# First expert gather on the tensor engine: when its high-half matmuls may begin in the four token banks

A Trainium2 kernel in raw Bass, reviewed for correctness before it was run.

## The reference

~~~python
import math
import jax, jax.numpy as jnp
from jax import lax
import numpy as np
D_MODEL = 1024
BATCH = 1
SEQ = 256
DEPTH = 2
EPS = 1e-6
A_GROUPS = 4
A_GROUP_DIM = 128
A_CHUNK = 128
A_WIDTH = A_GROUPS * A_GROUP_DIM
B_WINDOWS = (2, 4, 8, 16)
B_GROUPS = 4
B_GROUP_DIM = 128
B_WIDTH = B_GROUPS * B_GROUP_DIM
C_HEADS = 8
C_HEAD = 64
C_WIDTH = C_HEADS * C_HEAD
C_DECAY_LORA = 64
C_AAA_LORA = 64
C_GATE_LORA = 128
C_LORA = C_DECAY_LORA + C_AAA_LORA + C_GATE_LORA
C_PROJ = 3 * C_WIDTH + C_LORA
C_GN_EPS = 64e-5
D_HEADS = 8
D_HEAD = 64
D_WIDTH = D_HEADS * D_HEAD
D_GROUPS = 2
D_STATE = 128
D_CONV = 4
D_CHUNK = 128
D_CONV_DIM = D_WIDTH + 2 * D_GROUPS * D_STATE
N_BRANCH = 4
BRANCH_WIDTH = 512
IN_SPLITS = (2 * A_WIDTH, B_WIDTH, C_PROJ, D_WIDTH, D_CONV_DIM, D_HEADS, N_BRANCH * D_MODEL)
IN_DIM = sum(IN_SPLITS)
D_FF = 3584
N_EXPERTS = 8
TOP_K = 2
N_DENSE = (DEPTH + 1) // 2
N_MOE = DEPTH // 2
kernel_name = 'hybrid_gated_4mixer_moe_trunk'
F32 = jnp.float32
def split_cols(z, sizes):
    out, start = [], 0
    for s in sizes:
        out.append(z[..., start:start + s])
        start += s
    return out
def rmsnorm(x, g):
    xf = x.astype(F32)
    y = xf * lax.rsqrt(jnp.mean(xf * xf, axis=-1, keepdims=True) + EPS)
    return (y * g).astype(x.dtype)
def token_shift(x):
    return jnp.pad(x, ((0, 0), (1, 0), (0, 0)))[:, :-1]
def causal_depthwise_conv(x, w, b):
    k_w, ch = w.shape
    y = lax.conv_general_dilated(x, w[:, None, :], window_strides=(1,), padding=[(k_w - 1, 0)],
                                 dimension_numbers=('NWC', 'WIO', 'NWC'), feature_group_count=ch)
    return y + b
def mixer_spatial_gating(uv, ln_g, ln_b, w_s, b_s):
    bsz, t_len, _ = uv.shape
    u, v = jnp.split(jax.nn.gelu(uv), 2, axis=-1)
    vf = v.astype(F32)
    mu = jnp.mean(vf, axis=-1, keepdims=True)
    var = jnp.mean(jnp.square(vf - mu), axis=-1, keepdims=True)
    v = ((vf - mu) * lax.rsqrt(var + EPS) * ln_g + ln_b).astype(uv.dtype)
    v = v.reshape(bsz, t_len // A_CHUNK, A_CHUNK, A_GROUPS, A_GROUP_DIM)
    causal = jnp.tril(jnp.ones((A_CHUNK, A_CHUNK), dtype=bool))
    w = jnp.where(causal, w_s, jnp.zeros_like(w_s))
    v = jnp.einsum('gts,bcsge->bctge', w, v) + b_s.T[None, None, :, :, None]
    return u * v.reshape(bsz, t_len, A_WIDTH)
def mixer_pool(p, w_pool, scale):
    bsz, t_len, _ = p.shape
    pf = p.astype(F32)
    cs = jnp.pad(jnp.cumsum(pf, axis=1), ((0, 0), (1, 0), (0, 0)))
    count = jnp.arange(1, t_len + 1, dtype=F32)[None, :, None]
    outs = []
    for gi, win in enumerate(B_WINDOWS):
        sl = slice(gi * B_GROUP_DIM, (gi + 1) * B_GROUP_DIM)
        c = cs[:, :, sl]
        hi = c[:, 1:]
        lo = jnp.pad(c[:, :t_len + 1 - win], ((0, 0), (win - 1, 0), (0, 0)))
        mean = (hi - lo) / jnp.minimum(count, float(win))
        outs.append(mean - pf[:, :, sl])
    pooled = jnp.stack(outs, axis=2).astype(p.dtype)
    y = jnp.einsum('btge,gef->btgf', pooled, w_pool).reshape(bsz, t_len, B_WIDTH)
    return y * scale
def rwkv7_step(state, inp):
    r_t, w_t, k_t, v_t, kk_t, b_t = inp
    s_kk = jnp.einsum('bhvk,bhk->bhv', state, kk_t)
    state = state * w_t[:, :, None, :] - s_kk[..., None] * b_t[:, :, None, :] + v_t[..., None] * k_t[:, :, None, :]
    return state, jnp.einsum('bhvk,bhk->bhv', state, r_t)
def mixer_rwkv7(zc, mix, w0, w2, a0, a2, g2, k_k, k_a, r_k, ln_g, ln_b):
    bsz, t_len, _ = zc.shape
    zc = zc + (token_shift(zc) - zc) * mix
    r, k, v, lw, la, lg = split_cols(zc, (C_WIDTH, C_WIDTH, C_WIDTH, C_DECAY_LORA, C_AAA_LORA, C_GATE_LORA))
    w_log = -jax.nn.softplus(-(w0 + jnp.tanh(lw) @ w2).astype(F32)) - 0.5
    decay = jnp.exp(-jnp.exp(w_log))
    a = jax.nn.sigmoid((a0 + la @ a2).astype(F32))
    g = jax.nn.sigmoid(lg) @ g2
    heads = lambda t: t.astype(F32).reshape(bsz, t_len, C_HEADS, C_HEAD)
    r, k, v, a, decay = heads(r), heads(k), heads(v), heads(a), heads(decay)
    kk = k * k_k.astype(F32).reshape(C_HEADS, C_HEAD)
    kk = kk / jnp.maximum(jnp.linalg.norm(kk, axis=-1, keepdims=True), 1e-12)
    k = k * (1.0 + (a - 1.0) * k_a.astype(F32).reshape(C_HEADS, C_HEAD))
    tm = lambda t: jnp.moveaxis(t, 1, 0)
    s0 = jnp.zeros((bsz, C_HEADS, C_HEAD, C_HEAD), F32)
    _, o = lax.scan(rwkv7_step, s0, (tm(r), tm(decay), tm(k), tm(v), tm(kk), tm(kk * a)))
    o = jnp.moveaxis(o, 0, 1)
    mu = jnp.mean(o, axis=-1, keepdims=True)
    var = jnp.mean(jnp.square(o - mu), axis=-1, keepdims=True)
    o = ((o - mu) * lax.rsqrt(var + C_GN_EPS)).reshape(bsz, t_len, C_WIDTH) * ln_g + ln_b
    bonus = jnp.sum(r * k * r_k.astype(F32), axis=-1, keepdims=True) * v
    o = o + bonus.reshape(bsz, t_len, C_WIDTH)
    return (o * g).astype(zc.dtype)
def ssd_chunked(xh, dt, a_head, bm, cm):
    bsz, t_len, n_h, p_dim = xh.shape
    nc, lc, ng, ne, ns = t_len // D_CHUNK, D_CHUNK, D_GROUPS, n_h // D_GROUPS, D_STATE
    xd = (xh * dt[..., None]).reshape(bsz, nc, lc, ng, ne, p_dim)
    a = (dt * a_head).reshape(bsz, nc, lc, ng, ne).transpose(0, 3, 4, 1, 2)
    bc = bm.reshape(bsz, nc, lc, ng, ns)
    cc = cm.reshape(bsz, nc, lc, ng, ns)
    a_cs = jnp.cumsum(a, axis=-1)
    causal = jnp.tril(jnp.ones((lc, lc), dtype=bool))
    seg = a_cs[..., :, None] - a_cs[..., None, :]
    decay_in = jnp.exp(jnp.where(causal, seg, -jnp.inf))
    cb = jnp.einsum('bclgn,bcsgn->bgcls', cc, bc)
    y_diag = jnp.einsum('bgcls,bgecls,bcsgep->bclgep', cb, decay_in, xd)
    decay_to_end = jnp.exp(a_cs[..., -1:] - a_cs)
    states = jnp.einsum('bclgn,bgecl,bclgep->cbgepn', bc, decay_to_end, xd)
    chunk_decay = jnp.exp(a_cs[..., -1]).transpose(3, 0, 1, 2)
    def carry_step(h, inp):
        s_c, d_c = inp
        return h * d_c[..., None, None] + s_c, h
    h0 = jnp.zeros(states.shape[1:], states.dtype)
    _, prev = lax.scan(carry_step, h0, (states, chunk_decay))
    y_off = jnp.einsum('bclgn,cbgepn,bgecl->bclgep', cc, prev, jnp.exp(a_cs))
    return (y_diag + y_off).reshape(bsz, t_len, n_h, p_dim)
def mixer_ssd(zg, xbc, dt_raw, conv_w, conv_b, dt_bias, a_log, d_skip, norm_g):
    bsz, t_len, _ = xbc.shape
    xbc = jax.nn.silu(causal_depthwise_conv(xbc, conv_w, conv_b))
    xs, bm, cm = split_cols(xbc, (D_WIDTH, D_GROUPS * D_STATE, D_GROUPS * D_STATE))
    xh = xs.astype(F32).reshape(bsz, t_len, D_HEADS, D_HEAD)
    dt = jax.nn.softplus(dt_raw.astype(F32) + dt_bias)
    a_head = -jnp.exp(a_log.astype(F32))
    y = ssd_chunked(xh, dt, a_head,
                    bm.astype(F32).reshape(bsz, t_len, D_GROUPS, D_STATE),
                    cm.astype(F32).reshape(bsz, t_len, D_GROUPS, D_STATE))
    y = y + d_skip[:, None] * xh
    y = y.reshape(bsz, t_len, D_WIDTH) * jax.nn.silu(zg.astype(F32))
    return rmsnorm(y, norm_g).astype(zg.dtype)
def swiglu(h, wg, wu, wd):
    return (jax.nn.silu(h @ wg) * (h @ wu)) @ wd
def moe_swiglu(h, router, wg, wu, wd):
    logits = jnp.einsum('btd,de->bte', h, router).astype(F32)
    top_v, top_i = lax.top_k(logits, TOP_K)
    probs = jax.nn.softmax(top_v, axis=-1)
    combine = jnp.sum(jax.nn.one_hot(top_i, N_EXPERTS, dtype=F32) * probs[..., None], axis=-2)
    out = jnp.zeros_like(h)
    for e in range(N_EXPERTS):
        out = out + swiglu(h, wg[e], wu[e], wd[e]) * combine[..., e:e + 1].astype(h.dtype)
    return out
def setup_inputs(seed: int = 0) -> dict:
    key = jax.random.key(seed)
    ks = iter(jax.random.split(key, 48))
    nrm = lambda shape, s: jax.random.normal(next(ks), shape, F32) * s
    L = DEPTH
    x = nrm((BATCH, SEQ, D_MODEL), 1.0)
    norm_mix_g = 1.0 + nrm((L, D_MODEL), 0.02)
    w_in = nrm((L, D_MODEL, IN_DIM), D_MODEL ** -0.5)
    a_ln_g = 1.0 + nrm((L, A_WIDTH), 0.02)
    a_ln_b = nrm((L, A_WIDTH), 0.02)
    a_w_s = nrm((L, A_GROUPS, A_CHUNK, A_CHUNK), A_CHUNK ** -0.5)
    a_b_s = 1.0 + nrm((L, A_GROUPS, A_CHUNK), 0.1)
    b_w_pool = nrm((L, B_GROUPS, B_GROUP_DIM, B_GROUP_DIM), B_GROUP_DIM ** -0.5)
    b_scale = 1.0 + nrm((L, B_WIDTH), 0.1)
    c_mix = jax.random.uniform(next(ks), (L, C_PROJ), F32)
    c_w0 = jax.random.uniform(next(ks), (L, C_WIDTH), F32, -6.5, -1.5)
    c_w2 = nrm((L, C_DECAY_LORA, C_WIDTH), 0.1)
    c_a0 = nrm((L, C_WIDTH), 0.1)
    c_a2 = nrm((L, C_AAA_LORA, C_WIDTH), 0.1)
    c_g2 = nrm((L, C_GATE_LORA, C_WIDTH), C_GATE_LORA ** -0.5)
    c_k_k = 0.85 + nrm((L, C_WIDTH), 0.02)
    c_k_a = 1.0 + nrm((L, C_WIDTH), 0.02)
    c_r_k = nrm((L, C_HEADS, C_HEAD), 0.1)
    c_ln_g = 1.0 + nrm((L, C_WIDTH), 0.02)
    c_ln_b = nrm((L, C_WIDTH), 0.02)
    d_conv_w = nrm((L, D_CONV, D_CONV_DIM), D_CONV ** -0.5)
    d_conv_b = nrm((L, D_CONV_DIM), 0.02)
    dt0 = jnp.exp(jax.random.uniform(next(ks), (L, D_HEADS), F32, math.log(1e-3), math.log(1e-1)))
    d_dt_bias = dt0 + jnp.log(-jnp.expm1(-dt0))
    d_a_log = jnp.log(jax.random.uniform(next(ks), (L, D_HEADS), F32, 1.0, 16.0))
    d_skip = 1.0 + nrm((L, D_HEADS), 0.1)
    d_norm_g = 1.0 + nrm((L, D_WIDTH), 0.02)
    w_branch = nrm((L, N_BRANCH, BRANCH_WIDTH, D_MODEL), BRANCH_WIDTH ** -0.5)
    w_out = nrm((L, D_MODEL, D_MODEL), D_MODEL ** -0.5)
    norm_ffn_g = 1.0 + nrm((L, D_MODEL), 0.02)
    ffn_w_gate = nrm((N_DENSE, D_MODEL, D_FF), D_MODEL ** -0.5)
    ffn_w_up = nrm((N_DENSE, D_MODEL, D_FF), D_MODEL ** -0.5)
    ffn_w_down = nrm((N_DENSE, D_FF, D_MODEL), D_FF ** -0.5)
    moe_router = nrm((N_MOE, D_MODEL, N_EXPERTS), D_MODEL ** -0.5)
    moe_w_gate = nrm((N_MOE, N_EXPERTS, D_MODEL, D_FF), D_MODEL ** -0.5)
    moe_w_up = nrm((N_MOE, N_EXPERTS, D_MODEL, D_FF), D_MODEL ** -0.5)
    moe_w_down = nrm((N_MOE, N_EXPERTS, D_FF, D_MODEL), D_FF ** -0.5)
    norm_final_g = 1.0 + nrm((D_MODEL,), 0.02)
    return {'x': x, 'norm_mix_g': norm_mix_g, 'w_in': w_in,
            'a_ln_g': a_ln_g, 'a_ln_b': a_ln_b, 'a_w_s': a_w_s, 'a_b_s': a_b_s,
            'b_w_pool': b_w_pool, 'b_scale': b_scale,
            'c_mix': c_mix, 'c_w0': c_w0, 'c_w2': c_w2, 'c_a0': c_a0, 'c_a2': c_a2, 'c_g2': c_g2,
            'c_k_k': c_k_k, 'c_k_a': c_k_a, 'c_r_k': c_r_k, 'c_ln_g': c_ln_g, 'c_ln_b': c_ln_b,
            'd_conv_w': d_conv_w, 'd_conv_b': d_conv_b, 'd_dt_bias': d_dt_bias, 'd_a_log': d_a_log,
            'd_skip': d_skip, 'd_norm_g': d_norm_g,
            'w_branch': w_branch, 'w_out': w_out, 'norm_ffn_g': norm_ffn_g,
            'ffn_w_gate': ffn_w_gate, 'ffn_w_up': ffn_w_up, 'ffn_w_down': ffn_w_down,
            'moe_router': moe_router, 'moe_w_gate': moe_w_gate, 'moe_w_up': moe_w_up, 'moe_w_down': moe_w_down,
            'norm_final_g': norm_final_g}
def reference(x, norm_mix_g, w_in, a_ln_g, a_ln_b, a_w_s, a_b_s, b_w_pool, b_scale,
              c_mix, c_w0, c_w2, c_a0, c_a2, c_g2, c_k_k, c_k_a, c_r_k, c_ln_g, c_ln_b,
              d_conv_w, d_conv_b, d_dt_bias, d_a_log, d_skip, d_norm_g,
              w_branch, w_out, norm_ffn_g, ffn_w_gate, ffn_w_up, ffn_w_down,
              moe_router, moe_w_gate, moe_w_up, moe_w_down, norm_final_g):
    bsz, t_len, _ = x.shape
    for l in range(DEPTH):
        h = rmsnorm(x, norm_mix_g[l])
        z = h @ w_in[l]
        z_a, z_b, z_c, z_dz, z_dxbc, z_ddt, z_g = split_cols(z, IN_SPLITS)
        y_a = mixer_spatial_gating(z_a, a_ln_g[l], a_ln_b[l], a_w_s[l], a_b_s[l])
        y_b = mixer_pool(z_b, b_w_pool[l], b_scale[l])
        y_c = mixer_rwkv7(z_c, c_mix[l], c_w0[l], c_w2[l], c_a0[l], c_a2[l], c_g2[l],
                          c_k_k[l], c_k_a[l], c_r_k[l], c_ln_g[l], c_ln_b[l])
        y_d = mixer_ssd(z_dz, z_dxbc, z_ddt, d_conv_w[l], d_conv_b[l], d_dt_bias[l],
                        d_a_log[l], d_skip[l], d_norm_g[l])
        branches = jnp.stack([y_a, y_b, y_c, y_d], axis=2)
        proj = jnp.einsum('btkc,kcd->btkd', branches, w_branch[l])
        gates = jax.nn.sigmoid(z_g.astype(F32)).reshape(bsz, t_len, N_BRANCH, D_MODEL).astype(x.dtype)
        merged = jnp.sum(gates * proj, axis=2)
        x = x + merged @ w_out[l]
        h = rmsnorm(x, norm_ffn_g[l])
        if l % 2 == 0:
            i = l // 2
            x = x + swiglu(h, ffn_w_gate[i], ffn_w_up[i], ffn_w_down[i])
        else:
            i = l // 2
            x = x + moe_swiglu(h, moe_router[i], moe_w_gate[i], moe_w_up[i], moe_w_down[i])
    return rmsnorm(x, norm_final_g)
_drawn_inputs = setup_inputs
def setup_inputs(seed=0):
    import zlib
    import numpy as np
    out = dict(_drawn_inputs(seed))
    spreads = {}
    factors = {'a_ln_g': 7.618,
     'a_ln_b': 19.559,
     'c_w2': 3.808,
     'c_k_k': 17.387,
     'c_k_a': 7.959,
     'c_ln_g': 13.368,
     'c_ln_b': 11.775,
     'norm_final_g': 7.176,
     'd_conv_b': 5.29,
     'd_norm_g': 5.83,
     'norm_ffn_g': 4.179}
    for name, (base, spread) in spreads.items():
        noise = np.random.default_rng([zlib.crc32(name.encode()), seed]).standard_normal(out[name].shape)
        drawn = base * np.exp(spread * noise) if base else spread * noise
        out[name] = __import__('jax').numpy.asarray(drawn.astype(out[name].dtype))
    for name, factor in factors.items():
        out[name] = (out[name] * factor).astype(out[name].dtype)
    return out
~~~

## The kernel before

This version failed with a data race:

~~~text
PsumBankConflict: PSUM bank conflict (core 0): PE WRITE(g2) and the earlier DVE READ(g2) both use PSUM bank 2, partitions 0-31, and nothing orders them: the earlier instruction is DVE instruction #936 and engine PE is only synchronized with DVE instructions through #935. Two engines may not access one 2048-byte PSUM bank within the same 32-partition quadrant at the same time, reads included and whether or not their bytes overlap (here partitions 0-127 on DVE and 0-127 on PE): the bank is one single-ported RAM per partition and the hardware does not arbitrate. On trn2 the NEFF runs to completion and NRT reports TRAINIUM_NC_ERROR_TYPE_PSUM_COLLISION (NRT_EXEC_COMPLETED_WITH_ERR, code 1004), a colliding read can return corrupted data and a colliding Activation or DVE write is mostly dropped; measured for every pairing of a PE write, an Activation read or write and a DVE read or write in one block, clean across quadrants and across banks. Order the two with a semaphore wait, or put them on different banks. (neuron-cc's scheduler fences such pairs, in a pass concourse does not run; Tile serializes the accesses to each PSUM bank.)
[cut]
~~~

Parts that the change does not touch are left out, as marked.

~~~python
from contextlib import ExitStack
import concourse.bass as bass
from concourse import mybir
F32 = mybir.dt.float32
F32R = mybir.dt.float32r
ALU = mybir.AluOpType
ACT = mybir.ActivationFunctionType
AX_X = mybir.AxisListType.X
P = 128
T = 256
D = 1024
DT = D // P
L = 2
NCH = T // P
FF = 3584
FT = FF // P
E = 8
H = 8
HEADS = [0, 2, 4, 6, 1, 3, 5, 7]
S_ORDER = [0, 4, 1, 5, 2, 6, 3, 7]
CT = 14
CAP = 96
BLK = 16
CW = BLK * P
RING = 6
EPS = 1e-6
GN_EPS = 64e-5
DECAY = 0.6065306597126334
FLOOR = 1e-24
Z_UNITS = [("zg", 0), ("zg", 1), ("xbc", 0), ("xbc", 1), ("xbc", 2), ("xbc", 3), ("v", 0), ("v", 1), ("u", 0), ("u", 1),
           ("b", 0), ("b", 1)] + [("c", i) for i in range(CT // 2)]
NZ = len(Z_UNITS)
NS = 11
N_SLOTS = 5
HALF = 1024
MERGE_ORDER = [0, 1, 3, 2]
STEPS = 8
N_MERGE = 3 * STEPS
MERGE_CHUNKS = [(_s, _u) for _s in range(STEPS - 2) for _u in range(3)] + [(6, 0), (6, 1), (7, 0), (7, 1), (6, 2), (7, 2)]
SIDE = [("cw", 8), ("ss", 4), ("bo", 8), ("sr", 4), ("kt", 4)]
# ... lines 41 to 46 left out
N_OUT = DT // 2
N_LATE = N_MERGE + N_OUT
N_MIX = NZ + N_LATE
N_GU = FT
N_DOWN = DT * FT // BLK
GROUPS = FF // 512
N_FFN = N_GU + N_DOWN
# ... lines 54 to 56 left out
N_CHUNKS = MOE0 + E * N_FFN
PP_LIST = [("norm_mix", 8), ("norm_ffn", 8), ("mix", 14), ("w0", 4), ("a0", 4), ("k_k", 4), ("k_a", 4), ("r_k", 4),
# ... lines 59 to 64 left out
NPP = _n
LEVELS = 6
CC_LIST = [("ones", T), ("eps", 1), ("gn_eps", 1), ("ident", P), ("heads", P), ("strict_up", P), ("incl_up", P), ("low2", P), ("up2", P),
           ("off", LEVELS * P), ("slots", CAP), ("slot", 1), ("count", 4 * T), ("reset", 4 * T), ("sel", H * P)]
EARLY = 16
# ... lines 70 to 73 left out
NCC = _n
N_KEPT = CC["count"]
WINDOWS = (2, 4, 8, 16)
SW_LIST = [("w_s", 512), ("pool", 512), ("w2a2", 512), ("g2", 512), ("dt", 64), ("router", 64)]
# ... lines 78 to 81 left out
NSW = _n
NREP = 3 * 512
M_USES = ([("norm1", 0), ("dt", 1), ("cb", 2), ("xt0", 3), ("xt1", 0), ("bt", 1), ("dtT", 2)]
# ... lines 85 to 105 left out
G_USES = [((u, i), n % 4) for n, (u, i) in enumerate(Z_UNITS)]
# ... lines 107 to 118 left out
M_PLAN, M_TOTAL = bank_plan(M_USES)
# ... lines 120 to 123 left out
SIDE_END = _n
G_PLAN, G_TOTAL = bank_plan(G_USES)
def trunk(nc, x_in, stream, pp_in, cc_in, sw_in, rep_in, out):
    with ExitStack() as ctx:
        def sb(name, shape):
            return ctx.enter_context(nc.sbuf_tensor(name, shape, F32))
        def sem(name):
            return ctx.enter_context(nc.semaphore(name))
# ... lines 132 to 134 left out
        h_high = ctx.enter_context(nc.sbuf_tensor("h_high", [P, DT, T], F32R))
# ... lines 136 to 151 left out
        gbank = [ctx.enter_context(nc.psum_tensor(f"g{i}", [P, 512], F32)) for i in range(4)]
        mbank = [ctx.enter_context(nc.psum_tensor(f"m{i}", [P, 512], F32)) for i in range(4)]
# ... lines 154 to 283 left out
        S = {n: sem(n) for n in (
# ... lines 285 to 287 left out
            "cum_ready e_ready kr_ready krsq ss_ready ss_sqrt rk_ready ab_ready x_ready "
            "s0_ready cent osq yc_ready gated b_done logits_top probs comb_ready xg_ready scale_ready chosen_ready htok_high_ready htok_low_ready slot_ready back_turned y_low_out rows_in rows_ready rows_turned crow_filled h_again "
            "out_ready counted htok_done flag_ready put_ready back_ready "
            "by_head_ready spread_ready sr_ready vr_ready reset_ready y_high_ready y_low_ready mg_high_ready mg_low_ready hg_filled weights_filled hg_high_ready hg_ready silu_tok hid_ready hid_turned eu_high_ready eu_ready y_ready zeroed back_filled back_drained h_split h_split_high gu_part").split()}
        flag = ctx.enter_context(nc.sbuf_tensor("flag", [P, 2], mybir.dt.int32))
# ... lines 293 to 385 left out
        def _(pe):
# ... lines 387 to 626 left out
                    for q in range(2):
                        m_free(pe, l, f"W{q}{c}")
                        for i in range(4):
                            slot = 4 * q + i
                            hd = HEADS[slot]
                            o = mb(f"W{q}{c}")[:, i * 64:(i + 1) * 64]
                            last = mm(o, sc[:, slot, 2, :], cv[:, c, hd * 64:(hd + 1) * 64], True, c == 0)
                            if c:
                                last = mm(o, ar[half(hd), hd // 2, c, 0, :], s0[half(hd), hd // 2, :], False, True)
                        fill(l, f"W{q}{c}", last)
                    side(f"U{c}")
                    for q in range(2):
                        m_done(pe, l, f"z{q}{LEVELS - 1}{c}")
                    m_done(pe, l, f"W0{c}")
                    m_done(pe, l, f"W1{c}")
                    m_free(pe, l, f"U{c}")
                    for slot, hd in enumerate(HEADS):
                        last = mm(mb(f"U{c}")[:, hd * 64:(hd + 1) * 64], zz[:, slot, :], wb[:, slot * 64:(slot + 1) * 64])
                    fill(l, f"U{c}", last)
                    side(f"O{c}")
                    m_done(pe, l, f"U{c}")
                    m_free(pe, l, f"O{c}")
                    for slot, hd in enumerate(HEADS):
                        o = mb(f"O{c}")[half(hd), (hd // 2) * P:(hd // 2 + 1) * P]
                        mm(o, cv[:, c, hd * 64:(hd + 1) * 64], sc[:, slot, 3, :], True, False)
                        last = mm(o, ub[:, hd * 64:(hd + 1) * 64], sc[:, slot, 1, :], False, c == 0)
                        if c:
                            last = mm(o, s0[half(hd), hd // 2, :], ar[half(hd), hd // 2, c, 1, :], False, True)
                    fill(l, f"O{c}", last)
                    if c == 0:
                        m_done(pe, l, "kt")
                        m_done(pe, l, "nt")
                        m_free(pe, l, "S")
                        for hd in range(H):
                            o = mb("S")[half(hd), (hd // 2) * 64:(hd // 2 + 1) * 64]
                            mm(o, kbt[:, 0, hd * 64:(hd + 1) * 64], cv[:, 0, hd * 64:(hd + 1) * 64], True, False)
                            last = mm(o, kbt[:, 1, hd * 64:(hd + 1) * 64], ub[:, hd * 64:(hd + 1) * 64], False, True)
                        fill(l, "S", last)
                side("mu")
                m_done(pe, l, "O1")
                two_banks(l, "mu", lambda j: heads, lambda j: oo[:, j, :])
                side("va")
                pe.wait_ge(S["osq"], l + 1)
                head_sums(l, "va", tiles(7696, 4))
                side("vr")
                pe.wait_ge(S["vr_ready"], l + 1)
                over_heads(l, "vr")
            ys = [yA, yB, yC, yD]
            def halves(l, m, b):
                pe.wait_ge(z_low_ready, 2 * (l * N_LATE + m) + b + 1)
                return half_slot(l, m, b), half_ring(ring_low, l, m, b)
            def merge_quarters(l, lo, hi):
                for n in range(lo, hi):
                    (step, unit), part = MERGE_CHUNKS[n // 4], n % 4
                    half, quarter = part // 2, part % 2
                    wh, wl = halves(l, n // 4, half)
                    if unit < 2:
                        if part == 0:
                            g_free(pe, l, ("gate", step, unit))
                        for k in range(4 * quarter, 4 * quarter + 4):
                            last = three(gb(("gate", step, unit))[:, half * T:(half + 1) * T], wh[:, quarter, k % 4, :], wl[:, quarter, k % 4, :],
                                         h_high[:, k, :], h_low[quarter][:, k % 4, :], k == 0, k == DT - 1)
                    else:
                        branch = MERGE_ORDER[step // 2]
                        if part == 0:
                            pe.wait_ge(S["y_low_ready"], 2 * (4 * l + step // 2 + 1))
                        if quarter == 0:
                            g_free(pe, l, ("pj", step, half))
                        for k in range(4):
                            last = three(gb(("pj", step, half))[:, quarter * T:(quarter + 1) * T], wh[:, quarter, k, :], wl[:, quarter, k, :],
                                         y_high[:, k, :], y_low[branch][:, k, :], k == 0, k == 3)
                    if quarter:
                        last.then_inc(chunks_used if half else half_used, 1)
            def merge(l):
                merge_quarters(l, SIDE_END, 12 * STEPS)
                for i, b in ((0, 0), (1, 0), (0, 1), (1, 1), (2, 0), (2, 1), (3, 0), (3, 1)):
                    wh, wl = halves(l, N_MERGE + i, b)
                    if b == 0:
                        g_free(pe, l, ("out", i))
                    for j in range(2):
                        for k in range(4):
                            kt = 4 * b + k
                            if i == 0 and j == 0 and k % 2 == 0:
                                pe.wait_ge(S["mg_low_ready"], 4 * l + kt // 2 + 1)
                            last = three(gb(("out", i))[:, j * T:(j + 1) * T], wh[:, j, k, :], wl[:, j, k, :],
                                         mg_high[:, kt, :], mg_low[kt // 2][:, kt % 2, :], kt == 0 and j == 0, kt == DT - 1)
                    last.then_inc(chunks_used if b else half_used, 1)
                    if l == 1 and (i, b) == (2, 1):
                        routed(0)
                        routed(1)
                    if l == 1 and (i, b) == (3, 0):
                        routed(2)
                        tokens(0)
            def routed(i):
                pe.wait_ge(sq_ready, 4 * (2 * L - 1) + i + 1)
                if i == 0:
                    m_free(pe, 1, "norm2")
                for c in range(NCH):
                    for k in (2 * i, 2 * i + 1):
                        last = mm(mbank[0][:, c * E:(c + 1) * E], sq[:, k, c * P:(c + 1) * P], ones[:, 0:E], c == 0 and k == 0, k == DT - 1)
                if i == 3:
                    fill(1, "norm2", last)
                else:
                    pe.wait_ge(m_drained[1], L * M_TOTAL[1])
                pe.wait_ge(S["xg_ready"], i + 1)
                for c in range(NCH):
                    for k in (2 * i, 2 * i + 1):
                        last = mm(mbank[1][:, c * E:(c + 1) * E], xg[:, k, c * P:(c + 1) * P],
                                  sw[:, SW["router"] + E * k:SW["router"] + E * (k + 1)], c == 0 and k == 0, k == DT - 1)
                if i == 3:
                    last.then_inc(m_filled[1], 1)
            def tokens(i):
                for c in range(NCH):
                    bank, n = G_PLAN[("out", 2 * i + c)]
                    pe.wait_ge(g_drained[bank], L * G_TOTAL[bank])
                for c in range(NCH):
                    for j in range(4):
                        last = pe.transpose(gbank[2 * i + c][:, j * P:(j + 1) * P], xg[:, 4 * i + j, c * P:(c + 1) * P], ident)
                    last.then_inc(S["htok_done"], 1)
            def norm_sum(l, stage, n):
                m_free(pe, l, stage)
                for j in range(DT):
                    if j % 2 == 0:
                        pe.wait_ge(sq_ready, 4 * n + j // 2 + 1)
                    last = mm(mb(stage)[:, 0:T], ones, sq[:, j, :], j == 0, j == DT - 1)
                fill(l, stage, last)
            def ffn_split():
                low = [ring_low[:, i, :].rearrange("p (b m) -> p b m", b=BLK) for i in range(RING)]
                high = [w_high[:, i, :].rearrange("p (b m) -> p b m", b=BLK) for i in range(2)]
                for s in range(FT):
                    pe.wait_ge(low_ready, NS + s + 1)
                    if s >= 4:
                        pe.wait_ge(ffn_drained, s - 3)
                    if s == 0:
                        both = [(k, j) for k in range(DT) for j in range(2)]
                    else:
                        both = [(k, j) for j in range(2) for k in range(DT)]
                    for k, j in both:
                        if s == 0 and j == 0 and k % 2 == 0:
                            pe.wait_ge(S["h_split"], 4 + k // 2 + 1)
                        last = three(gbank[s % 4][:, j * T:(j + 1) * T], high[s % 2][:, DT * j + k, :],
                                     low[(FFN0 + s) % RING][:, DT * j + k, :], h_high[:, k, :], h_low[k // 4][:, k % 4, :],
                                     k == 0 and (s > 0 or j == 0), k == DT - 1)
                    last.then_inc(chunks_used, 1)
                for k in range(FT - 2):
                    n = N_GU + k // 2
                    if k % 2 == 0:
                        pe.wait_ge(low_ready, NS + n + 1)
                    if k == 0 or k > FT - 4:
                        pe.wait_ge(ffn_drained, FT - 3 if k == 0 else k + 1)
                    for d in range(DT):
                        last = three(mbank[d // 2][:, (d % 2) * T:(d % 2 + 1) * T], high[n % 2][:, (k % 2) * DT + d, :],
                                     low[(FFN0 + n) % RING][:, (k % 2) * DT + d, :], gu_high[:, k, :], gu_low[:, k, :],
                                     k == 0 and d % 2 == 0, False)
                    if k % 2:
                        last.then_inc(chunks_used, 1)
                n = N_FFN - 1
                pe.wait_ge(low_ready, NS + n + 1)
                pe.wait_ge(ffn_drained, FT)
                for i in range(4):
                    for k in (FT - 2, FT - 1):
                        for j in range(2):
                            d = 2 * i + j
                            last = three(mbank[i][:, j * T:(j + 1) * T], high[n % 2][:, (k % 2) * DT + d, :],
                                         low[(FFN0 + n) % RING][:, (k % 2) * DT + d, :], gu_high[:, k, :], gu_low[:, k, :], False, k == FT - 1)
                    last.then_inc(ffn_pair if i < 3 else chunks_used, 1)
            def expert_chunk(e, n):
                slot = (N_CHUNKS + n) % RING
                pe.wait_ge(landed[slot], e * (16 * N_FFN // RING) + 16 * ((N_CHUNKS + n) // RING + 1))
                return ring[:, slot, :]
            def overflowed(e):
                done = e * (2 * GROUPS + 4) + (FT + 4)
                for n in range(N_GU):
                    w = expert_chunk(e, n).rearrange("p (k j m) -> p k j m", k=4, j=4)
                    if n % 4 == 0:
                        pe.wait_ge(ffn_drained, done + 2 * (n // 4))
                    up, half_k = n % 4 // 2, n % 2
                    for k in range(4):
                        for j in range(4):
                            last = mm(gbank[2 * up + j // 2][:, (j % 2) * T:(j % 2 + 1) * T], w[:, k, j, :], h[:, 4 * half_k + k, :],
                                      half_k == 0 and k == 0 and j % 2 == 0, half_k == 1 and k == 3)
                    last.then_inc(chunks_used, 1)
                pe.wait_ge(ffn_drained, done + 2 * GROUPS)
                for k in range(FT):
                    if k % 2 == 0:
                        w = expert_chunk(e, N_GU + k // 2).rearrange("p (b m) -> p b m", b=BLK)
                    for d in range(DT):
                        last = mm(mbank[d // 2][:, (d % 2) * T:(d % 2 + 1) * T], w[:, (k % 2) * DT + d, :], gu[:, k, :],
                                  k == 0 and d % 2 == 0, k == FT - 1)
                    if k % 2:
                        last.then_inc(chunks_used, 1)
            def gather(pair, first=False):
                def block(src, i, j):
                    k = 2 * i + j
                    for c in range(NCH):
                        last = mm(gbank[i][:, j * 2 * CAP:(j + 1) * 2 * CAP], src[:, c, k * P:(k + 1) * P], put_r[:, c, :],
                                  src is htok_high and j == 0 and c == 0, src is htok_low and c == 1)
                    return last
                if first:
                    for i in range(4):
                        for j in range(2):
                            block(htok_high, i, j)
                    pe.wait_ge(S["htok_low_ready"], 4)
                for i in range(4):
                    for src in ((htok_low,) if first else (htok_high, htok_low)):
                        for j in range(2):
                            last = block(src, i, j)
                    last.then_inc(S["hg_filled"], 1)
                pe.wait_ge(S["comb_ready"], 1)
                for par in range(2):
                    for c in range(NCH):
                        weight = comb_tok[:, c, par:par + 1] if first else comb_tok[:, c, bass.ds(pair * 2 + (2 + par), 1)]
                        last = mm(mbank[1][0:CAP, 4 * CAP + par:4 * CAP + par + 1], put[:, c, par * CAP:(par + 1) * CAP], weight,
                                  par == 0 and c == 0, c == 1)
                last.then_inc(S["weights_filled"], 1)
            def give_back(lo, bank=mbank):
                for i in (lo, lo + 1):
                    for j in range(2):
                        k = 2 * i + j
                        o = bank[i % 2][:, j * T:(j + 1) * T]
                        mm(o, ytok_high[:, k * P:(k + 1) * P], back, True, False)
                        last = mm(o, ytok_low[:, k * P:(k + 1) * P], back, False, True)
                    last.then_inc(S["back_filled"], 1)
            def experts():
                with pe.Fori(0, E // 2 - 1) as pair:
                    for par in range(2):
                        expert(lambda n, c: pair * (2 * n) + (par * n + c), lambda n, c: pair * n + c, par)
                        if par:
                            gather(pair)
                        expert_end(lambda n, c: pair * (2 * n) + (par * n + c), par)
                for par in range(2):
                    expert(lambda n, c: (E - 2 + par) * n + c, lambda n, c: (E // 2 - 1) * n + c, par)
                    expert_end(lambda n, c: (E - 2 + par) * n + c, par)
                pe.wait_ge(S["y_low_out"], 2 * E + 2)
                pe.wait_ge(S["back_ready"], 2 * E + 1)
                give_back(0)
                give_back(2, gbank)
            def expert_pass(at, n, par):
                wl = ring_low[:, (MOE0 + n) % RING, :].rearrange("p (k f) -> p k f", k=4)
                wh = we_high[n % 3][:, :].rearrange("p (k f) -> p k f", k=4)
                pe.wait_ge(low_ready, at(N_FFN, L * NS + N_FFN + n + 1))
                for k in range(4):
                    if n < N_GU:
                        bank = gbank[2 * (n // 4 % 2) + n % 4 // 2]
                        kt, mine = 4 * (n % 2) + k, slice(par * CAP, (par + 1) * CAP)
                        last = three(bank[0:CAP, :], hg_high[:, kt, mine], hg_low[:, kt, mine], wh[:, k, :], wl[:, k, :],
                                     kt == 0, kt == DT - 1)
                    else:
                        kt = 2 * (n - N_GU) + k // 2
                        last = three(mbank[2 + k % 2][0:CAP, :], eu_high[:, kt, :], eu_low[:, kt, :], wh[:, k, :], wl[:, k, :],
                                     kt == 0, kt == FT - 1)
                last.then_inc(chunks_used, 1)
            LAST_PART = 37
            def expert(at, pair_at, par):
                for n in range(LAST_PART):
                    if n < 2 and par == 0:
                        pe.wait_ge(S["hg_ready"], pair_at(4, 2 * n + 2))
                    if n == 2 and par == 0:
                        pe.wait_ge(S["hg_ready"], pair_at(4, 4))
                    if n < N_GU and n % 4 == 0:
                        pe.wait_ge(S["hid_ready"], at(GROUPS, max(n // 4 - 1, 0)))
                    if n >= N_GU and n % 2 == 0:
                        pe.wait_ge(S["eu_ready"], at(GROUPS, (n - N_GU) // 2 + 1))
                    expert_pass(at, n, par)
                    if n == 2:
                        pe.wait_ge(S["y_low_out"], at(2, 2))
                        pe.wait_ge(S["back_ready"], at(2, 1))
                        if par == 0:
                            pe.wait_ge(S["slot_ready"], pair_at(1, 1))
                        give_back(0)
                    if n == 4:
                        pe.wait_ge(S["back_drained"], at(4, 2))
                        give_back(2)
                    if n >= 6 and (n - 6) % 4 == 0 and n <= 30:
                        g = (n - 6) // 4
                        pe.wait_ge(S["hid_ready"], at(GROUPS, g + 1))
                        if g == 0:
                            pe.wait_ge(S["back_drained"], at(4, 4))
                            for c in range(NCH):
                                last = pe.transpose(mbank[c][0:CAP, 4 * CAP:4 * CAP + P], put[:, c, par * CAP:(par + 1) * CAP], ident)
                            last.then_inc(S["back_turned"], 1)
                        elif g == 1:
                            pe.wait_ge(S["back_ready"], at(2, 3))
                        else:
                            pe.wait_ge(S["eu_ready"], at(GROUPS, g - 1))
                        for j in range(4):
                            last = pe.transpose(mbank[g % 2][:, j * CAP:(j + 1) * CAP], hid_tok[:, g % 2, j * P:(j + 1) * P],
                                                ident[0:CAP, 0:CAP])
                        last.then_inc(S["hid_turned"], 1)
                if par:
                    pe.wait_ge(S["put_ready"], pair_at(2 * NCH, 4 * NCH))
                    pe.wait_ge(S["eu_ready"], at(GROUPS, GROUPS))
            def expert_end(at, par):
                for n in range(LAST_PART, N_FFN):
                    if n >= N_GU and n % 2 == 0:
                        pe.wait_ge(S["eu_ready"], at(GROUPS, (n - N_GU) // 2 + 1))
                    expert_pass(at, n, par)
            def router():
                routed(3)
                tokens(1)
                pe.wait_ge(S["chosen_ready"], 1)
                mm(mbank[1][:, 16:24], const("incl_up"), chosen[:, 0, :], True, True)
                mm(mbank[1][:, 24:32], ones[:, 0:P], chosen[:, 0, :], False, False)
                mm(mbank[1][:, 24:32], const("incl_up"), chosen[:, 1, :], False, True)
                mm(mbank[1][:, 32:40], ones[:, 0:P], chosen[:, 0, :], False, False)
                mm(mbank[1][:, 32:40], ones[:, 0:P], chosen[:, 1, :], False, True).then_inc(S["counted"], 1)
                pe.wait_ge(S["flag_ready"], 1)
                pe.wait_ge(S["put_ready"], 2 * NCH)
                pe.wait_ge(S["htok_high_ready"], 4)
                gather(0, True)
            def again():
                pe.wait_ge(S["back_drained"], 4 * E + 4)
                for c in range(NCH):
                    pe.transpose(mbank[0][0:E, c * P:(c + 1) * P], place_tok[:, c, 0:E], ident)
                    last = pe.transpose(mbank[1][0:E, c * P:(c + 1) * P], comb_tok[:, c, 0:E], ident)
                last.then_inc(S["rows_turned"], 1)
                pe.wait_ge(S["rows_in"], 1)
                for c in range(NCH):
                    last = mm(mbank[2][:, c * P:(c + 1) * P], ones[:, 0:P], rstd[:, c * P:(c + 1) * P])
                for e in range(E):
                    last = mm(gbank[e // 2][:, (e % 2) * T:(e % 2 + 1) * T], ident[0:E, e:e + 1].to_broadcast([E, P]), routeT[:, 0, :])
                last.then_inc(S["crow_filled"], 1)
                pe.wait_ge(S["h_again"], 1)
            chosen = rt[:, 0:16].rearrange("p (c e) -> p c e", c=NCH)
            for l in range(L):
                norm_sum(l, "norm1", 2 * l)
                project(l, 0, 14)
                mixer_d_rows(l)
                project(l, 15, 16)
                mixer_d_states(l)
                mixer_d_out(l, 0)
                project(l, 16, 17)
                mixer_d_out(l, 1)
                mixer_a(l)
                project(l, 17, 18)
                mixer_d_norm(l)
                mixer_b(l)
                project(l, 18, NZ)
                mixer_c(l)
                merge(l)
                if l == 0:
                    norm_sum(l, "norm2", 2 * l + 1)
                    pe.wait_ge(h_ready, 2 * DT * l + 2 * DT)
                    for i in range(4):
                        pe.wait_ge(g_drained[i], (l + 1) * G_TOTAL[i])
                        pe.wait_ge(m_drained[i], (l + 1) * M_TOTAL[i])
                    ffn_split()
                else:
                    router()
                    experts()
                    overflow = pe.value_load(flag[0:1, 0:1], min_val=0, max_val=1)
                    with pe.If(overflow > 0):
                        again()
                        with pe.Fori(0, E) as e:
                            overflowed(e)
            for j in range(DT):
                if j % 2 == 0:
                    pe.wait_ge(sq_ready, 4 * 2 * L + j // 2 + 1)
                last = mm(mbank[3][:, 0:T], ones, sq_last[:, j, :], j == 0, j == DT - 1)
            last.then_inc(m_filled[0], 1)
        @block.scalar
        def _(act):
            q = Count(act, a_seq)
            A = nc.scalar.activation
            act.wait_ge(consts_in, 16)
            eps = cc[:, CC["eps"]:CC["eps"] + 1]
            gn_eps = cc[:, CC["gn_eps"]:CC["gn_eps"] + 1]
            def drain(l, stage, ins):
                q.add(ins, m_drained[M_PLAN[stage][0]])
            def norm(x_done, stage_filled, root, sq=sq, total=mbank[0]):
                A(small[:, 63:64], eps, ACT.Sqrt).then_inc(a_seq, 1)
                q.n[id(a_seq)] = q.n.get(id(a_seq), 0) + 1
                for i in range(4):
                    x_done(i)
                    q.add(A(sq[:, 2 * i:2 * i + 2, :], x[:, 2 * i:2 * i + 2, :], ACT.Square), sq_ready)
                stage_filled()
                root(A(rms[:, :], total[:, 0:T], ACT.Sqrt, scale=1.0 / D, bias=eps))
            def evacuate(l, units):
                for unit in units:
                    name, i = unit
                    act.wait_ge(chunks_used, unit_chunk(l, unit) + 1)
                    src = gb(unit)[:, :]
                    two = src.rearrange("p (j t) -> p j t", j=2)
                    if name == "zg":
                        ins = A(zg[:, 2 * i:2 * i + 2, :], two, ACT.Silu)
                    elif name == "xbc":
                        ins = A(xbc[:, 2 * i:2 * i + 2, 3:T + 3], two, ACT.Copy)
                    elif name == "v":
                        ins = A(vtok[:, i, :], src, ACT.Gelu_apprx_tanh)
                    elif name == "u":
                        ins = A(u[:, 2 * i:2 * i + 2, :], two, ACT.Gelu_apprx_tanh)
                    elif name == "b":
                        ins = A(zb[:, 2 * i:2 * i + 2, 16:T + 16], two, ACT.Copy)
                    else:
                        ins = A(zc[:, 2 * i:2 * i + 2, 1:T + 1], two, ACT.Copy)
                    q.add(ins, g_drained[G_PLAN[unit][0]])
            def mixer_d_dt(l):
                act.wait_ge(S["dt_raw"], l + 1)
                q.step(A(d_abs, d_raw, ACT.Abs))
                q.step(A(d_abs, d_abs, ACT.Exp, scale=-1.0))
                q.step(A(ahead[0:H, 0:1], par(l, "a_log", rows=H), ACT.Exp))
                q.step(A(d_ln, d_abs, ACT.Ln, bias=1.0), S["dt_exp"])
            def mixer_d(l):
# ... lines 1030 to 1330 left out
        def _(pool):
            q = Count(pool, p_seq)
            G = nc.gpsimd
# ... lines 1334 to 1360 left out
        def _(dve):
            q = Count(dve, v_seq)
            V = nc.vector
            TT = V.tensor_tensor
# ... lines 1365 to 1878 left out
            def htok_lows(i, c):
                dve.wait_ge(S["htok_high_ready"], 2 * i + c + 1)
                two = slice(i * 512, (i + 1) * 512)
                V.scalar_tensor_tensor(htok_low[:, c, two], gbank[2 * i + c][:, :], tok_scale[:, c:c + 1], htok_high[:, c, two],
                                       ALU.mult, ALU.subtract).then_inc(S["htok_low_ready"], 1)
            def again():
                own = Count(dve, S["rows_ready"])
# ... lines 1886 to 1936 left out
def kernel(x, norm_mix_g, w_in, a_ln_g, a_ln_b, a_w_s, a_b_s, b_w_pool, b_scale, c_mix, c_w0, c_w2, c_a0, c_a2, c_g2,
# ... lines 1938 to 1999 left out
    put = {"ident": i == j, "ones": np.ones((P, T)), "heads": i // 64 == j // 64, "strict_up": i < j, "incl_up": i <= j,
           "low2": (i > j) & (i // 2 == j // 2), "up2": (i < j) & (i // 2 == j // 2), "off": np.concatenate(off, 1),
           "count": np.tile(np.concatenate([1.0 / np.minimum(t + 1, w) for w in (2, 4, 8, 16)]), (P, 1)),
           "reset": np.tile((np.arange(4 * T) % P != 0), (P, 1)),
           "sel": np.concatenate([np.repeat(i == hd, P, 1) for hd in range(H)], 1),
           "eps": np.full((P, 1), EPS), "gn_eps": np.full((P, 1), GN_EPS),
           "slots": np.tile(np.arange(CAP), (P, 1)), "slot": np.arange(P)[:, None]}
# ... lines 2007 to 2013 left out
    for name, a in (("x_in", xt), ("stream", stream), ("pp_in", pp), ("cc_in", cc), ("sw_in", sw), ("rep_in", rep)):
        arrays[name] = a
        args.append(nc.dram_tensor(name, a.shape, F32, kind="ExternalInput").ap())
    args.append(nc.dram_tensor("out", (P, DT, T), F32, kind="ExternalOutput").ap())
# ... lines 2018 to 2022 left out
~~~

## The change

Before the first pair of experts runs, PE gathers the selected tokens into the four `gbank` banks as a product with `put_r`, in two passes: all `htok_high` blocks first, then all `htok_low` blocks added on top. The same banks still hold the transposed tokens from which DVE forms `htok_low`, so PE has to let DVE finish with a bank before overwriting it. The change takes the banks two at a time, waiting for two `htok_low` results before banks 0 and 1 and for all four before banks 2 and 3. The high blocks of the first two banks can then still overlap the computation of the last two low halves.

~~~diff
--- before.py
+++ after.py
@@ -823,11 +823,12 @@
                                   src is htok_high and j == 0 and c == 0, src is htok_low and c == 1)
                     return last
                 if first:
                     for i in range(4):
+                        if i % 2 == 0:
+                            pe.wait_ge(S["htok_low_ready"], i + 2)
                         for j in range(2):
                             block(htok_high, i, j)
-                    pe.wait_ge(S["htok_low_ready"], 4)
                 for i in range(4):
                     for src in ((htok_low,) if first else (htok_high, htok_low)):
                         for j in range(2):
                             last = block(src, i, j)
~~~

## The check

The check is the build for the chip, then a run in the instruction-level simulator with its race detector on. The run must end, and the outputs must be finite and agree with the reference within bounds. The ways it can end:

A. it passes
B. a data race: two accesses to the same memory (SBUF, PSUM or DRAM) that nothing orders, a PSUM bank conflict among them
C. a semaphore race: a wait that different increments can meet, or an increment or clear that is not ordered with a wait and can change what the wait sees
D. deadlock or hang: instructions wait on each other for ever, whether the build finds the cycle, the simulator stops, or the run times out
E. NaN or inf turns up in an output or on the way
F. wrong values: finite, but they differ from the reference by more than the check allows
G. a read of memory that was never written or still holds another tile's data, or an access out of bounds
H. the build refuses the kernel: no space, an operand or instruction that the hardware rules do not allow, or a check of the builder such as low-precision accumulation
I. the chip stops the program with an error

## The review, before the run

**Banks g0 to g3, the place of the reported conflict.** `tokens(i)` transposes into `gbank[2 * i + c]`. DVE reads that bank in `htok_lows(i, c)`, and the same instruction ends with `.then_inc(S["htok_low_ready"], 1)`. The increment therefore comes from the reader itself, at completion.

The helper waits for `htok_high_ready` at `2 * i + c + 1`, so its natural order is (0,0), (0,1), (1,0), (1,1). Counts 1, 2, 3 and 4 then mean that g0, g1, g2 and g3 have been read.

In the new loop, i = 0 waits for 2 and then PE writes g0. i = 1 writes g1 under the same wait. i = 2 waits for 4 and writes g2, and i = 3 writes g3. Each first write follows the read of its bank.

The old report fits this order. PE was synchronized through DVE #935 and the unordered read of g2 was #936, which matches `htok_lows(1, 0)` directly after the last DVE work that PE had waited for. g0 and g1 raised no report before g2 did.

**The other reader of these banks.** The instruction that produces `htok_high` must read the same banks. `router()` has `pe.wait_ge(S["htok_high_ready"], 4)` before `gather(0, True)`, so all four are finished.

**Low operands.** The second pass reads `htok_low[:, c, ...]` for every k and both c, so it needs all four results. The old wait for 4 after the high loop is gone, but the wait at i = 2 already reached 4 on the same in-order engine.

**Semaphore counts.** The waits 2 and 4 are met by one engine's increments in program order. The old code also waited for exactly 4, so the total is unchanged. No other producer appears in the visible lines.

**Deadlock.** The high blocks carry no `then_inc`. The first PE signal in `gather` is `hg_filled`, which already came after the wait for 4. Waiting earlier withholds no signal that DVE or ACT could need. `htok_lows` itself depends only on `htok_high_ready`, and PE has passed that at 4.

**Accumulation flags.** Per bank, only `src is htok_high and j == 0 and c == 0` starts a group, and that clears the bits of the whole bank. The j = 1 block uses columns 192 to 383 with clear bits, so its c = 0 matmul overwrites and its c = 1 matmul adds. The low pass adds to both. Interleaving banks between the passes is harmless, since each bank has its own bits and nothing else writes g0 to g3 in between. This agrees with the Trainium skill's page "PSUM — Partial Sum Buffer": a group started once may keep adding into columns whose bits are set. The 384 columns fit in one bank.

**Later users.** `hg_filled` is raised once per bank, after its last low block, so drains of bank i overlap PE writes to other banks only. `expert` waits for `hg_ready` at 2 before pass 0 writes g0, and at 4 before pass 2 writes g1. The `gather(pair)` calls have `first=False`; they skip the changed lines, as does the weights matmul in `mbank[1]`.

**Operands.** `put_r` is behind `put_ready` at `2 * NCH` = 4 in `router()`. Shapes, dtypes and the order of the sums in each bank are unchanged, so the numerics stay as they were.

**Least trust.** The calls to `htok_lows` are in lines left out. If they ran in another order, say (0,0) then (1,0), a count of 2 would not cover g1. The helper's wait expression and the old report both speak against that. A second conflict hidden behind the first one, in the expert phase, is the other remaining risk; the visible waits there look complete.

Chances: A 0.88, B 0.06, C 0.01, D 0.015, E 0.005, F 0.015, G 0.005, H 0.005, I 0.005.

Forecast: A

## The result

The version deadlocked.

~~~text
DeadlockException: Deadlock detected!
simulate(): machine quiescent with 14 timeline(s) still parked — deadlock:
  core 0 I-11198: parked on SemWait { wait: SyncWait { sync_type: semaphore, id: 201, ant_name: Some("put_ready"), wait_mode: sem_ge_imm, wait_value: Some(20), wait_reg: None }, receive_overhead_ns: 12 }
  core 0 I-14164: parked on SemWait { wait: SyncWait { sync_type: semaphore, id: 106, ant_name: Some("chunks_used"), wait_mode: sem_ge_imm, wait_value: Some(468), wait_reg: None }, receive_overhead_ns: 8 }
  core 0 I-14166: parked on DeviceAcquire { device: Engine { engine: Activation, component: WAIT_STAGE }, role: OTHER, parts: DeviceParts { mask: 65535, mode: 0 } }
  core 0 I-17181: parked on SemWait { wait: SyncWait { sync_type: semaphore, id: 134, ant_name: Some("high_ready"), wait_mode: sem_ge_imm, wait_value: Some(399), wait_reg: None }, receive_overhead_ns: 7 }
  core 0 I-17183: parked on DeviceAcquire { device: Engine { engine: DVE, component: WAIT_STAGE }, role: OTHER, parts: DeviceParts { mask: 65535, mode: 0 } }
  core 0 I-17185: parked on DeviceAcquire { device: Engine { engine: DVE, component: WAIT_STAGE }, role: OTHER, parts: DeviceParts { mask: 65535, mode: 0 } }
  core 0 I-17187: parked on DeviceAcquire { device: Engine { engine: DVE, component: WAIT_STAGE }, role: OTHER, parts: DeviceParts { mask: 65535, mode: 0 } }
  core 0 I-17189: parked on DeviceAcquire { device: Engine { engine: DVE, component: WAIT_STAGE }, role: OTHER, parts: DeviceParts { mask: 65535, mode: 0 } }
  core 0 I-17191: parked on DeviceAcquire { device: Engine { engine: DVE, component: WAIT_STAGE }, role: OTHER, parts: DeviceParts { mask: 65535, mode: 0 } }
  core 0 I-17193: parked on DeviceAcquire { device: Engine { engine: DVE, component: WAIT_STAGE }, role: OTHER, parts: DeviceParts { mask: 65535, mode: 0 } }
  core 0 I-17195: parked on DeviceAcquire { device: Engine { engine: DVE, component: WAIT_STAGE }, role: OTHER, parts: DeviceParts { mask: 65535, mode: 0 } }
  core 0 I-17197: parked on DeviceAcquire { device: Engine { engine: DVE, component: WAIT_STAGE }, role: OTHER, parts: DeviceParts { mask: 65535, mode: 0 } }
  core 0 I-17408: parked on SemWait { wait: SyncWait { sync_type: semaphore, id: 97, ant_name: Some("barrier_Pool_Activation_PE_DVE_SP_release"), wait_mode: sem_ge_imm, wait_value: Some(1), wait_reg: None }, receive_overhead_ns: 0 }
[cut]
~~~

## The repair

A later version passed the same check. Against the failing version:

~~~diff
--- before.py
+++ after.py
@@ -847,18 +847,20 @@
                         o = bank[i % 2][:, j * T:(j + 1) * T]
                         mm(o, ytok_high[:, k * P:(k + 1) * P], back, True, False)
                         last = mm(o, ytok_low[:, k * P:(k + 1) * P], back, False, True)
                     last.then_inc(S["back_filled"], 1)
             def experts():
                 with pe.Fori(0, E // 2 - 1) as pair:
                     for par in range(2):
                         expert(lambda n, c: pair * (2 * n) + (par * n + c), lambda n, c: pair * n + c, par)
                         if par:
+                            pe.wait_ge(S["put_ready"], pair * (2 * NCH) + 4 * NCH)
+                            pe.wait_ge(S["eu_ready"], pair * (2 * GROUPS) + 2 * GROUPS)
                             gather(pair)
                         expert_end(lambda n, c: pair * (2 * n) + (par * n + c), par)
                 for par in range(2):
                     expert(lambda n, c: (E - 2 + par) * n + c, lambda n, c: (E // 2 - 1) * n + c, par)
                     expert_end(lambda n, c: (E - 2 + par) * n + c, par)
                 pe.wait_ge(S["y_low_out"], 2 * E + 2)
                 pe.wait_ge(S["back_ready"], 2 * E + 1)
                 give_back(0)
                 give_back(2, gbank)
@@ -908,21 +910,18 @@
                             last.then_inc(S["back_turned"], 1)
                         elif g == 1:
                             pe.wait_ge(S["back_ready"], at(2, 3))
                         else:
                             pe.wait_ge(S["eu_ready"], at(GROUPS, g - 1))
                         for j in range(4):
                             last = pe.transpose(mbank[g % 2][:, j * CAP:(j + 1) * CAP], hid_tok[:, g % 2, j * P:(j + 1) * P],
                                                 ident[0:CAP, 0:CAP])
                         last.then_inc(S["hid_turned"], 1)
-                if par:
-                    pe.wait_ge(S["put_ready"], pair_at(2 * NCH, 4 * NCH))
-                    pe.wait_ge(S["eu_ready"], at(GROUPS, GROUPS))
             def expert_end(at, par):
                 for n in range(LAST_PART, N_FFN):
                     if n >= N_GU and n % 2 == 0:
                         pe.wait_ge(S["eu_ready"], at(GROUPS, (n - N_GU) // 2 + 1))
                     expert_pass(at, n, par)
             def router():
                 routed(3)
                 tokens(1)
                 pe.wait_ge(S["chosen_ready"], 1)
~~~

## Which parts matter

Each of these was run through the same check:

- only the part of the repair at lines 856 to 856 (from `gather(pair)`) of the failing version: deadlocked, as before
- only the part of the repair at lines 917 to 919 (from `if par:`) of the failing version: passed the check

## Why

**The fault.** The deadlock comes from a wait at the end of `expert`, which the change did not touch:

`if par:` / `pe.wait_ge(S["put_ready"], pair_at(2 * NCH, 4 * NCH))`

`NCH = T // P` is 2, so the wait asks for `pair_at(4, 8)`. Inside `pe.Fori(0, E // 2 - 1)` there are three trips, and `pair_at` is `pair * n + c`. The values are 8, 12 and 16. Each of these waits is followed by `gather(pair)`, which collects tokens for the next pair.

After the loop, `experts()` calls `expert` for the last two experts with `(E // 2 - 1) * n + c` as `pair_at`. For `par` = 1 the value is 3 * 4 + 8 = 20, the number in the message: `put_ready`, `sem_ge_imm`, `wait_value: Some(20)`.

The router waits for `2 * NCH` = 4 before the first pair's gather. Four pairs at 4 each make 16. A count of 20 would belong to a fifth pair, and no gather follows this wait.

**Order of events.** In PE's code the wait stands after passes 0 to 36 of the last expert and before `expert_end`, which issues passes 37 to 41. PE parks there, so pass 37 never raises `chunks_used`.

A wait for `chunks_used` at 468 is parked too; the line after it in the message, which waits for the Activation engine, suggests that it is ACT's. With one increment per chunk, layer 0 gives 47 + 42 and layer 1's mixing gives 47. Seven experts give 294 and the last one's first 37 passes give 37, a total of 467. Pass 37 would be the 468th. The start at 136 is inferred, because the definition of `MOE0` is left out.

The instructions queued for DVE stand behind a wait for `high_ready` at 399. Its producer is left out, but it fits a chain held up by ACT.

**Why it shows only now.** The same lines stood in the version before, whose run stopped earlier at the bank conflict on g2. The change removed that report, and none of the parked waits printed (13 of 14 lines are shown) names `htok_low_ready`. The new waits have nothing to do with this deadlock.

**The repair.** It deletes the three lines from `expert` and places both waits in the loop before `gather(pair)`. The values there are the same: `pair * (2 * NCH) + 4 * NCH` and `pair * (2 * GROUPS) + 2 * GROUPS`.

The runs of parts decide. Adding the loop waits alone still deadlocked, since the old wait for 20 remained. Deleting the three lines alone passed. The deletion is the cure, and a real one: a requirement with no consumer is gone from the last pair.

The other deleted wait loses nothing in the last pair. Pass 40 in `expert_end` still waits for `eu_ready` at `at(GROUPS, 7)`, which is 56, the same value.

The waits added before `gather(pair)` are not needed for this check. They keep the dependency stated where the gather reads `put_r` and writes the banks.

**Not settled.** The increments of `put_ready` are left out, and the message does not print its value. That it ends at 16 is inferred. If some later instruction held back behind PE did raise it to 20, the hang would be a cycle, with the same cure. What orders the loop's gather when the three lines are merely deleted is also not shown.

## On a chip

It would hang on a chip too: PE would stand at a semaphore wait whose value does not arrive, and the execution would time out. This rests on the code's arithmetic and on the Trainium skill's page "Debugging Trainium Hangs", which gives unsatisfiable semaphore waits as a usual cause of kernel hangs.

## The review in hindsight

The review was right about the changed waits: the bank conflict went away, and `htok_low_ready` is not among the parked waits printed. It missed the fault in the phase behind the first report.

The step that went wrong is "A second conflict hidden behind the first one, in the expert phase, is the other remaining risk; the visible waits there look complete." It looked there for missing waits, and no wait there was evaluated for being too high. Its "Deadlock" paragraph weighed only the new waits for 2 and 4. It checked `put_ready` only at the router's value of 4.

The printed code was enough to raise the alarm. `expert` ends with a `put_ready` wait whenever `par` is set, and `experts()` calls it that way once more after the loop, with `(E // 2 - 1) * n + c`. Putting in the numbers gives 8, 12, 16 and then 20. In the loop each value is followed by `gather(pair)`; after the loop nothing is gathered. A count for a fifth pair, when eight experts make four pairs, should have moved much more than 0.015 to D.

## What to carry to other kernels

When a change removes the first reported fault, the code behind it may be running for the first time, so review that code as if it were new. Where a loop's last trip is peeled off and shares a helper with the body, evaluate every wait of the helper for that last call and ask who makes that increment. A wait that prepares the next trip belongs beside the code that uses it, inside the loop.
